# A change to a kernel

A Trainium2 kernel in Tile. Each change is traced through the code before it is run; then its result is given, and at the end why.

## The inputs

From the reference program:

~~~python
D_MODEL = 2048
BATCH = 1
SEQ = 512
DEPTH = 1
GRID_W = 64
CTX_LEN = 256
D_MIX = D_MODEL
D_S5 = D_MIX // 2
D_CONV = D_MIX - D_S5
S5_GROUP = 16
S5_GROUPS = D_S5 // S5_GROUP
S5_STATE = 64
N_DIR = 2
CONV_WIDTH = 3
D_IN = 2 * D_S5 + 4 * D_CONV
DEEPNORM_ALPHA = (2.0 * DEPTH) ** 0.25
DEEPNORM_BETA = (8.0 * DEPTH) ** -0.25
LN_EPS = 1e-6
DT_MIN = 1e-3
DT_MAX = 1e-1
kernel_name = 'hybrid_s5_shortconv_deepnorm_dit'
_drawn_inputs = setup_inputs
def setup_inputs(seed: int = 0) -> dict:
    key = jax.random.key(seed)
    ks = jax.random.split(key, 24)
    f32 = jnp.float32
    def nrm(k, shape, s):
        return s * jax.random.normal(k, shape, f32)
    s5_a = (DEPTH, N_DIR, S5_GROUPS, S5_STATE)
    s5_b = (DEPTH, N_DIR, S5_GROUPS, S5_STATE, S5_GROUP)
    s5_c = (DEPTH, N_DIR, S5_GROUPS, S5_GROUP, S5_STATE)
    n_idx = jnp.arange(S5_STATE, dtype=f32)
    return {
        'x': nrm(ks[0], (BATCH, SEQ, D_MODEL), 1.0),
        'c': nrm(ks[1], (BATCH, D_MODEL), 1.0),
        'ctx': nrm(ks[2], (BATCH, CTX_LEN, D_MODEL), 1.0),
        'c_ctx': nrm(ks[3], (D_MODEL,), 1.0),
        'w_ada': nrm(ks[4], (DEPTH, D_MODEL, 3 * D_MODEL), 0.5 * D_MODEL ** -0.5),
        'b_ada': nrm(ks[5], (DEPTH, 3 * D_MODEL), 0.02),
        'w_in': nrm(ks[6], (DEPTH, D_MODEL, D_IN), D_MODEL ** -0.5),
        's5_a_re': -0.5 + nrm(ks[7], s5_a, 0.01),
        's5_a_im': math.pi * n_idx + nrm(ks[8], s5_a, 0.01),
        's5_log_dt': jax.random.uniform(ks[9], (DEPTH, N_DIR, S5_GROUPS), f32,
                                        math.log(DT_MIN), math.log(DT_MAX)),
        's5_b_re': nrm(ks[10], s5_b, (2 * S5_GROUP) ** -0.5),
        's5_b_im': nrm(ks[11], s5_b, (2 * S5_GROUP) ** -0.5),
        's5_c_re': nrm(ks[12], s5_c, S5_STATE ** -0.5),
        's5_c_im': nrm(ks[13], s5_c, S5_STATE ** -0.5),
        's5_d': nrm(ks[14], (DEPTH, D_S5), 1.0),
        'w_glu': nrm(ks[15], (DEPTH, D_S5, D_S5), D_S5 ** -0.5),
        'b_glu': nrm(ks[16], (DEPTH, D_S5), 0.02),
        'conv_w': nrm(ks[17], (DEPTH, CONV_WIDTH, D_CONV), CONV_WIDTH ** -0.5),
        'conv_b': nrm(ks[18], (DEPTH, D_CONV), 0.02),
        'w_out': nrm(ks[19], (DEPTH, D_MIX, D_MODEL), DEEPNORM_BETA * D_MIX ** -0.5),
        'ln_g': 1.0 + nrm(ks[20], (DEPTH, D_MODEL), 0.02),
        'ln_b': nrm(ks[21], (DEPTH, D_MODEL), 0.02),
    }
def setup_inputs(seed=0):
    import zlib
    import numpy as np
    out = dict(_drawn_inputs(seed))
    spreads = {}
    factors = {'ctx': 64.0,
     'c_ctx': 64.0,
     'b_ada': 6.986,
     's5_a_re': 64.0,
     's5_a_im': 64.0,
     's5_log_dt': 64.0,
     's5_b_re': 64.0,
     's5_b_im': 64.0,
     's5_c_re': 64.0,
     's5_c_im': 64.0,
     'w_glu': 6.407,
     'b_glu': 64.0,
     'conv_b': 32.255,
     'ln_g': 8.265,
     'ln_b': 7.949}
    for name, (base, spread) in spreads.items():
        noise = np.random.default_rng([zlib.crc32(name.encode()), seed]).standard_normal(out[name].shape)
        drawn = base * np.exp(spread * noise) if base else spread * noise
        out[name] = __import__('jax').numpy.asarray(drawn.astype(out[name].dtype))
    for name, factor in factors.items():
        out[name] = (out[name] * factor).astype(out[name].dtype)
    return out
~~~

## The kernel

This version passes the check below. Parts that the changes do not touch are left out, as marked.

~~~python
import math
from contextlib import ExitStack
import concourse.bass as bass
import concourse.tile as tile
from concourse import mybir
from concourse._compat import with_exitstack
F32 = mybir.dt.float32
F32R = mybir.dt.float32r
I32 = mybir.dt.int32
AF = mybir.ActivationFunctionType
OP = mybir.AluOpType
P = 128
D = 2048
KT = 16
SEQ = 512
CTX = 256
L = 8
NCH = 64
NCX = 32
NU = NCH + NCX
NG = 64
H = 16
ALPHA = 2.0 ** 0.25
EPS = 1e-6
MAGIC = 12582912.0
class _Clock:
    def __init__(self):
        self.t = {"pe": 0.0, "dve": 0.0, "act": 0.0, "pool": 0.0, "sp": 0.0}
        self.hw = self.floor = self.bw = 0.0
        self.last = None
        self.wr, self.rd, self.who = {}, {}, {}
    @staticmethod
    def key(x):
        return getattr(x, "tensor", x).name
    def ready(self, *xs):
        return max(self.wr.get(self.key(x), 0.0) for x in xs)
    def free(self, x):
        k = self.key(x)
        return max(self.wr.get(k, 0.0), self.rd.get(k, 0.0))
class _Pool:
    def __init__(self, cm, clock):
        self._cm, self._c, self._rings, self._all = cm, clock, {}, []
    def __enter__(self):
        self._p = self._cm.__enter__()
        self._floor = self._c.floor
        return self
    def __exit__(self, *a):
        if a[0] is None:
            self._c.floor = max([self._c.floor] + [self._c.free(t) for t in self._all])
        return self._cm.__exit__(*a)
    def tile(self, shape, dt, name, tag=None, bufs=1):
        t = self._p.tile(shape, dt, name=name, tag=tag or name, bufs=bufs)
        ring = self._rings.setdefault(tag or name, [])
        ring.append(t)
        self._all.append(t)
        self._c.rd[self._c.key(t)] = self._c.free(ring.pop(0)) if len(ring) > bufs else self._floor
        return t
class _Timed:
    def __init__(self, engine, name, clock):
        self._e, self._n, self._c = engine, name, clock
# ... lines 61 to 77 left out
    def __getattr__(self, what):
        f = getattr(self._e, what)
        def call(*a, **k):
# ... lines 81 to 97 left out
            else:
                if e == "dve" and any(c.key(x) == c.last for x in ins):
                    start += 0.12
                end = start + self.cost(what, a)
# ... lines 102 to 119 left out
):
# ... lines 121 to 123 left out
    ve, ac = _Timed(nc.vector, "dve", clk), _Timed(nc.scalar, "act", clk)
    pe, gp, sp = _Timed(nc.tensor, "pe", clk), _Timed(nc.gpsimd, "pool", clk), _Timed(nc.sync, "sp", clk)
    def pool(**k):
        return _Pool(tc.tile_pool(**k), clk)
    base = ctx.enter_context(pool(name="base", bufs=1))
    dram = ctx.enter_context(tc.tile_pool(name="dram", bufs=1, space=bass.MemoryType.DRAM))
# ... lines 130 to 132 left out
    def spill(nm, shape):
        return [dram.tile(shape, F32, name=f"{nm}{i}") for i in range(8)]
# ... lines 135 to 139 left out
    def slot(name, dt=F32):
        return base.tile([P, SEQ], dt, name=name, tag="hk", bufs=32)
    def cslot(name, dt=F32):
        return hcp.tile([P, CTX], dt, name=name, tag="hc", bufs=32)
    ident = base.tile([P, P], F32, name="ident")
    ones = base.tile([P, P], F32, name="ones")
    cs = base.tile([P, KT, 32], F32, name="cs")
    ss = base.tile([P, KT, 2, 2], F32, name="ss")
    bss = base.tile([P, KT, 2], F32, name="bss")
    cvw = base.tile([P, 8, 3], F32, name="cvw")
    cvb = base.tile([P, 8], F32, name="cvb")
    bgl = base.tile([P, 8], F32, name="bgl")
    def tt(out, a, b, op, e=None):
        (e or ve).tensor_tensor(out, a, b, op=op)
    LA, SA = 7, 2
    raws, his = {}, {}
    items = []
    def pair():
        return [base.tile([P, 512], F32R, name=nm, tag=nm, bufs=3) for nm in ("whi", "wlo")]
    def add(src, consume, alloc=pair):
        items.append((src, consume, alloc))
    st = {"load": 0, "split": 0, "pos": 0}
    def load():
        j = st["load"]
        r = base.tile([P, 512], F32, name="raw", tag="raw", bufs=5)
        sp.dma_start(r, items[j][0])
        raws[j] = r
        st["load"] += 1
    def ahead(i):
        while st["load"] < min(i + LA + 1, len(items)) or st["split"] < min(i + SA + 1, len(items)):
            if st["split"] < min(i + SA + 1, st["load"]):
                j = st["split"]
                hi, lo = items[j][2]()
                r = raws.pop(j)
                ac.activation(hi, r, AF.Copy)
                tt(lo, r, hi.bitcast(F32), OP.subtract)
                his[j] = (hi, lo)
                st["split"] += 1
            else:
                load()
    gens, pend = [], []
    def later(t, fn):
        pend.append((t + 0.5, fn))
    def bg(slack=2.0):
        while True:
# ... lines 185 to 190 left out
            for g in list(gens):
                if ck["dve"] >= ck["pe"] + slack:
                    return
                try:
                    if next(g) != "stall":
                        moved = True
                        break
# ... lines 198 to 203 left out
    def until(cond):
        while not cond():
            yield "stall"
    def drain():
        while gens or pend:
            ck["pe"] += 0.5
            bg()
    def need(cond):
        while not cond():
            ck["pe"] += 0.5
            bg()
    def run_items(upto, idle=False):
        while st["pos"] < upto and (gens or pend or not idle):
            i = st["pos"]
            ahead(i)
            items[i][1](*his.pop(i))
            st["pos"] += 1
            bg()
    PW = prm.tile([P, 2, L, NG], F32, name="PW")
    MW = prm.tile([P, 2, 2, NG], F32, name="MW")
    MC = prm.tile([P, 2, 2, NG], F32, name="MC")
    MT = [prm.tile([P, 2, 2, NG], F32, name=f"MT{i}") for i in range(5)]
    dsk = prm.tile([P, 8, 2], F32, name="dsk")
    lam = prm.tile([P, 3, NG], F32, name="lam")
    eye16 = prm.tile([P, H], F32, name="eye16")
    def make_m(m, z):
        ve.tensor_copy(m[:, 0, 0], z[:, 0])
        ve.tensor_copy(m[:, 0, 1], z[:, 0])
        ve.tensor_copy(m[:, 1, 0], z[:, 1])
        ve.tensor_scalar(m[:, 1, 1], z[:, 1], -1.0, None, op0=OP.mult)
    def bc(ap, n):
        return ap.unsqueeze(1).to_broadcast([ap.shape[0], n] + list(ap.shape[1:]))
    def cmul(o, m, z, tmp):
        tt(tmp, m, bc(z, 2), OP.mult)
        tt(o, tmp[:, 0], tmp[:, 1, ::-1], OP.add)
    def s5_params(hp):
        ve.tensor_copy(eye16, ident[:, 0:H])
        for j in range(1, 4):
            tt(eye16, eye16, ident[:, 32 * j:32 * j + H], OP.add)
        are, aim, ldt = lam[:, 0], lam[:, 1], lam[:, 2]
        n = 0
        def tmp():
            nonlocal n
            n += 1
            return hp.tile([P, NG], F32, name=f"pt{n}", tag="pt", bufs=22)
        def ts(o, a, s1, s2, o1, o2=None):
            if o2 is None:
                ve.tensor_scalar(o, a, s1, None, op0=o1)
            else:
                ve.tensor_scalar(o, a, s1, s2, op0=o1, op1=o2)
        def stt(o, a, s, b, o1, o2):
            ve.scalar_tensor_tensor(o, a, s, b, op0=o1, op1=o2)
        def rnd(o, a, mul, off):
            ts(o, a, mul, off, OP.mult, OP.add)
            ts(o, o, MAGIC, None, OP.add)
            ts(o, o, MAGIC, None, OP.subtract)
        def exp(o, v):
            xc, k, r, y, m = tmp(), tmp(), tmp(), tmp(), tmp()
            ki = hp.tile([P, NG], I32, name=f"ki{n}", tag="ki", bufs=2)
            ts(xc, v, -87.0, 88.0, OP.max, OP.min)
            rnd(k, xc, 1.44269504088896341, 0.0)
            yield 0
            stt(r, k, -0.693359375, xc, OP.mult, OP.add)
            stt(r, k, 2.12194440e-4, r, OP.mult, OP.add)
            ts(y, r, 1.9875691500e-4, None, OP.mult)
            for cf in (1.3981999507e-3, 8.3334519073e-3, 4.1665795894e-2, 1.6666665459e-1, 0.5, 1.0):
                stt(y, y, cf, r, OP.add, OP.mult)
                yield 0
            ts(y, y, 1.0, None, OP.add)
            ts(k, k, 127.0, 8388608.0, OP.add, OP.mult)
            ve.tensor_copy(ki, k)
            tt(y, y, ki.bitcast(F32), OP.mult)
            ts(m, v, -87.0, None, OP.is_ge)
            tt(o, y, m, OP.mult)
        yield from until(lambda: st["pos"] > 18)
        dt, e, th = tmp(), tmp(), tmp()
        yield from exp(dt, ldt)
        yield 0
        tt(th, are, dt, OP.mult)
        yield from exp(e, th)
        yield 0
        tt(th, aim, dt, OP.mult)
        k, r, z, s, c = tmp(), tmp(), tmp(), tmp(), tmp()
        rnd(k, th, 0.636619772367581343, 0.0)
        stt(r, k, -1.5703125, th, OP.mult, OP.add)
        stt(r, k, -4.837512969970703125e-4, r, OP.mult, OP.add)
        stt(r, k, -7.54978995489188e-8, r, OP.mult, OP.add)
        tt(z, r, r, OP.mult)
        ts(s, z, -1.9515295891e-4, 8.3321608736e-3, OP.mult, OP.add)
        tt(s, s, z, OP.mult)
        stt(s, s, -1.6666654611e-1, z, OP.add, OP.mult)
        tt(s, s, r, OP.mult)
        tt(s, s, r, OP.add)
        ts(c, z, 2.443315711809948e-5, -1.388731625493765e-3, OP.mult, OP.add)
        tt(c, c, z, OP.mult)
        stt(c, c, 4.166664568298827e-2, z, OP.add, OP.mult)
        stt(c, c, -0.5, z, OP.add, OP.mult)
        ts(c, c, 1.0, None, OP.add)
        yield 0
        k2, k4, m1, m2, m3, sn, cn = (tmp() for _ in range(7))
        rnd(k2, k, 0.5, -0.25)
        stt(m1, k2, -2.0, k, OP.mult, OP.add)
        rnd(k4, k2, 0.5, -0.25)
        stt(m2, k4, -2.0, k2, OP.mult, OP.add)
        tt(m3, m1, m2, OP.mult)
        stt(m3, m3, -2.0, m1, OP.mult, OP.add)
        tt(m3, m3, m2, OP.add)
        ts(m2, m2, -2.0, 1.0, OP.mult, OP.add)
        ts(m3, m3, -2.0, 1.0, OP.mult, OP.add)
        ts(k2, m1, -1.0, 1.0, OP.mult, OP.add)
        tt(sn, s, k2, OP.mult)
        tt(k4, c, m1, OP.mult)
        tt(sn, sn, k4, OP.add)
        tt(cn, c, k2, OP.mult)
        tt(k4, s, m1, OP.mult)
        tt(cn, cn, k4, OP.add)
        tt(sn, sn, m2, OP.mult)
        tt(cn, cn, m3, OP.mult)
        yield 0
        pw = [hp.tile([P, 2, NG], F32, name=f"pw{i}", tag="pw", bufs=3) for i in range(3)]
        t4 = hp.tile([P, 2, 2, NG], F32, name="pt4")
        a1 = hp.tile([P, 2, NG], F32, name="a1")
        cf = hp.tile([P, 2, NG], F32, name="cf")
        tt(a1[:, 0], e, cn, OP.mult)
        tt(a1[:, 1], e, sn, OP.mult)
        M1 = hp.tile([P, 2, 2, NG], F32, name="M1")
        make_m(M1, a1)
        nr, dn, u1, u2 = tmp(), tmp(), tmp(), tmp()
        ts(nr, a1[:, 0], -1.0, None, OP.add)
        tt(dn, are, are, OP.mult)
        tt(u1, aim, aim, OP.mult)
        tt(dn, dn, u1, OP.add)
        ve.reciprocal(dn, dn)
        tt(u1, nr, are, OP.mult)
        tt(u2, a1[:, 1], aim, OP.mult)
        tt(u1, u1, u2, OP.add)
        tt(cf[:, 0], u1, dn, OP.mult)
        tt(u1, a1[:, 1], are, OP.mult)
        tt(u2, nr, aim, OP.mult)
        tt(u1, u1, u2, OP.subtract)
        tt(cf[:, 1], u1, dn, OP.mult)
        make_m(MC, cf)
        yield 0
        cmul(pw[2], M1, cf, t4)
        make_m(MW, pw[2])
        yield 0
        cur = pw[0]
        ve.memset(cur[:, 0], 1.0)
        ve.memset(cur[:, 1], 0.0)
        for i in range(8):
            gp.tensor_copy(PW[0:64, :, 7 - i, :], cur[0:64])
            gp.tensor_copy(PW[64:128, :, i, :], cur[64:128])
            if i == 0:
                cur = a1
            else:
                nx = pw[1 + i % 2]
                cmul(nx, M1, cur, t4)
                cur = nx
            yield 0
        for i in range(5):
            make_m(MT[i], cur)
            if i < 4:
                nx = pw[1 + i % 2]
                cmul(nx, MT[i], cur, t4)
                cur = nx
            yield 0
    def head():
        with pool(name="head", bufs=1) as hp, \
                pool(name="hps", bufs=1, space=bass.MemoryType.PSUM) as ps:
            c2 = hp.tile([P, KT, 2], F32, name="c2")
            sp.dma_start(c2, c2_in)
            jp = hp.tile([P, P], I32, name="jp")
            gp.iota(jp, pattern=[[1, P]], base=0, channel_multiplier=-1)
            ve.tensor_scalar(ident, jp, 0.0, None, op0=OP.is_equal)
            gp.memset(ones, 1.0)
            gp.memset(cs, 0.0)
            ac.activation(cs[:, :, 0:2], c2, AF.Silu)
            xt = {}
            def load_x(q):
                t = hp.tile([P, D], F32, name="xt", tag="wa", bufs=7)
                if q == 0:
                    for f in range(4):
                        sp.dma_start(t[:, f * 512:(f + 1) * 512], x_in[0:P, f * 512:(f + 1) * 512])
                    xt[q] = t
                    return
                sp.dma_start(t, x_in[q * P:(q + 1) * P] if q < 4 else ctx_in[(q - 4) * P:(q - 3) * P])
                xt[q] = t
            def load_ada(k, hf):
                t = hp.tile([P, D], F32, name="wa", tag="wa", bufs=7)
                (ac if k + hf == 0 else gp).dma_start(t, wada_ss[k, hf])
                return t.rearrange("p (k c) -> p k c", k=8)
            epst = hp.tile([P, 1], F32, name="epst")
            ve.memset(epst, EPS)
            ev = 0
            order = [(k, hf) for k in range(KT) for hf in range(2)]
            wa = {}
            nload = 0
            def ada_ahead(n):
                nonlocal nload
                while nload < min(n, len(order)):
                    wa[order[nload]] = load_ada(*order[nload])
                    nload += 1
            for q in range(6):
                load_x(q)
            acc = [ps.tile([P, 512], F32, name=f"acc{i}") for i in range(6)]
            aps = ps.tile([P, 512], F32, name="aps")
            cps = ps.tile([P, 512], F32, name="cps")
            for k in range(KT):
                if k < 14:
                    xl[k], xc[k] = slot("xl"), cslot("xc")
                else:
                    xl[k] = hp.tile([P, SEQ], F32, name=f"xl{k}")
                    xc[k] = hp.tile([P, CTX], F32, name=f"xc{k}")
            sts, rss = {}, {}
            def stats(q):
                stt = hp.tile([P, 4, 6], F32, name="bst", tag="bst", bufs=2)
                mv = hp.tile([P, 2], F32, name="mv", tag="mv", bufs=3)
                for f in range(4):
                    ve.bn_stats(stt[:, f], xt[q][:, f * 512:(f + 1) * 512])
                    yield
                ve.bn_aggr(mv, stt)
                sts[q] = mv
                rss[q] = rstd_a(hp, mv[:, 1:2], epst)
                yield
            def norm(q):
                t = xt[q]
                yield from rstd_b(rss[q], sts[q][:, 1:2])
                ve.tensor_scalar(t, t, sts[q][:, 0:1], rss[q][:, 3:4], op0=OP.subtract, op1=OP.mult)
            def turn(q):
                t = xt[q]
                for k4 in range(4):
                    b = acc[(4 * q + k4) % 6]
                    for k in range(4):
                        kk = k4 * 4 + k
                        pe.transpose(b[:, k * P:(k + 1) * P], t[:, kk * P:(kk + 1) * P], ident)
                    for k in range(4):
                        kk = k4 * 4 + k
                        dst = xl[kk][:, q * P:(q + 1) * P] if q < 4 else xc[kk][:, (q - 4) * P:(q - 3) * P]
                        ac.activation(dst, b[:, k * P:(k + 1) * P], AF.Copy)
            def ada(k, hf):
                w = wa.pop((k, hf))
                for j in range(8):
                    pe.matmul(aps[32 * (j % 4):32 * (j % 4) + 32, 0:256], cs[:, hf * 8 + j], w[:, j],
                              start=hf == 0 and j < 4, stop=hf == 1 and j > 3)
                ada_ahead(2 * k + hf + 8)
            def do_k(k, whi, wlo, ms):
                lh, ll, ch, cl = hhi[k], hlo[k], chi[k], clo[k]
                for m in ms:
                    wh, wl = whi[:, m * P:(m + 1) * P], wlo[:, m * P:(m + 1) * P]
                    la = acc[m]
                    ca = acc[4 + m // 2][:, (m % 2) * 256:(m % 2) * 256 + 256]
                    for n_, (w, a, b) in enumerate(((wh, lh, ch), (wh, ll, cl), (wl, lh, ch))):
                        first, last = k == 0 and n_ == 0, k == KT - 1 and n_ == 2
                        pe.matmul(la, w, a, start=first, stop=last)
                        pe.matmul(ca, w, b, start=first and m % 2 == 0, stop=last and m % 2 == 1,
                                  skip_group_check=True)
            hbox["do_k"] = do_k
            def combine(k):
                part = hp.tile([P, 256], F32, name="part", tag="part", bufs=2)
                ac.activation(part, aps[:, 0:256], AF.Copy)
                yield
                for f in range(2):
                    pe.transpose(cps[:, f * P:(f + 1) * P], part[:, f * P:(f + 1) * P], ident)
                s = ss[:, k]
                p4 = cps[:, 0:256].rearrange("p (f j m) -> p f m j", f=2, j=4)[:, :, 0:2]
                ve.tensor_reduce(s, p4, op=OP.add, axis=mybir.AxisListType.X)
                tt(s, s, bss[:, k].unsqueeze(2).to_broadcast([P, 2, 2]), OP.add)
                ve.tensor_scalar(s[:, 1], s[:, 1], 1.0, None, op0=OP.add)
                yield
            def modulate(k):
                hhi[k], hlo[k] = slot("hhi", F32R), slot("hlo", F32R)
                chi[k], clo[k] = cslot("chi", F32R), cslot("clo", F32R)
                for m, x, hi, lo in ((0, xl, hhi, hlo), (1, xc, chi, clo)):
                    sh, sc = ss[:, k, 0, m:m + 1], ss[:, k, 1, m:m + 1]
                    ac.activation(hi[k], x[k], AF.Identity, scale=sc, bias=sh)
                    ve.tensor_scalar(x[k], x[k], sc, sh, op0=OP.mult, op1=OP.add)
                    tt(lo[k], x[k], hi[k].bitcast(F32), OP.subtract)
            for _ in stats(0):
                pass
            ada_ahead(1)
            for q in range(6):
                todo = [norm(q)] + ([stats(q + 1)] if q < 5 else [])
                if q == 0:
                    for _ in todo.pop(0):
                        pass
                while todo:
                    for g in list(todo):
                        try:
                            next(g)
                        except StopIteration:
                            todo.remove(g)
                if q == 0:
                    ada_ahead(4)
                    sp.dma_start(bss, b_ss)
                    sp.dma_start(cvw, cv_w)
                    sp.dma_start(cvb, cv_b)
                    sp.dma_start(bgl, b_glu)
                    sp.dma_start(lam, lam_in)
                    sp.dma_start(dsk, dsk_in)
                if q == 5:
                    ada(0, 0)
                    ada(0, 1)
                    c = combine(0)
                    next(c)
                turn(q)
                if q == 2:
                    for _ in range(4):
                        load()
            halves = [(k, ms) for k in range(KT) for ms in ((0, 1), (2, 3))]
            pos = 0
            def half():
                nonlocal pos
                k, ms = halves[pos]
                ahead(k)
                do_k(k, *his[k], ms)
                pos += 1
                if ms[0] == 2:
                    his.pop(k)
                    st["pos"] += 1
                bg()
            for k in range(KT):
                if k > 0:
                    ada(k, 0)
                    if k > 1:
                        half()
                    ada(k, 1)
                    c = combine(k)
                    next(c)
                if k > 1:
                    half()
                if k == 0:
                    ahead(0)
                next(c)
                modulate(k)
            while pos < len(halves):
                half()
            drain()
            for m in range(4):
                put_u(m, acc[m], acc[4 + m // 2][:, (m % 2) * 256:(m % 2) * 256 + 256],
                      hp.tile([P, D], F32, name="ut", tag="wa", bufs=7))
    def rstd_a(pool, var, epst):
        sd = pool.tile([P, 4], F32, name="sd", tag="sd", bufs=3)
        ac.activation(sd[:, 0:1], var, AF.Sqrt, bias=epst)
        return sd
    def rstd_b(sd, var):
        ve.reciprocal(sd[:, 1:2], sd[:, 0:1])
        yield
        ve.tensor_scalar(sd[:, 2:3], var, EPS, sd[:, 1:2], op0=OP.add, op1=OP.mult)
        yield
        tt(sd[:, 2:3], sd[:, 2:3], sd[:, 1:2], OP.mult)
        yield
        ve.tensor_scalar(sd[:, 2:3], sd[:, 2:3], -0.5, 1.5, op0=OP.mult, op1=OP.add)
        yield
        tt(sd[:, 3:4], sd[:, 2:3], sd[:, 1:2], OP.mult)
        yield
    def put_u(m, lat, cx, t):
        t = t[:, :L * NU].rearrange("p (s c) -> p s c", s=L)
        ac.activation(t[:, :, 0:NCH], lat.rearrange("p (s c) -> p s c", s=L), AF.Copy)
        ve.tensor_copy(t[:, :, NCH:NU], cx.rearrange("p (s c) -> p s c", s=L))
        ac.dma_start(Ud[m].rearrange("s p c -> p s c"), t)
    hbox, OB = {}, {}
    for k in range(KT):
        add(w_u[k], None)
    for m in range(4, 8):
        box = {}
        for pc in range(4):
            def f(whi, wlo, m=m, pc=pc, box=box):
                if pc == 0:
                    box["l"], box["c"] = bank(), bank()
                mm3(box["l"], whi, wlo, pc * 4, 4, hhi, hlo, KT)
                mm3(box["c"][:, :CTX], whi, wlo, pc * 4, 4, chi, clo, KT)
                if pc == 3:
                    put_u(m, box["l"], box["c"][:, :CTX], cvp.tile([P, L * NU], F32, name="ut", tag="cvs"))
            add(w_m[m - 4, pc], f)
    def conv_items(i, idx):
        box = {}
        def fin(w, ps):
            if w == 0:
                v = cvp.tile([P, 512], F32, name="cvv", tag="cvv", bufs=2)
                ac.activation(v, ps, AF.Copy)
                box["v"] = v
            elif w == 1:
                s = cvp.tile([P, L * NU], F32, name="cvs", tag="cvs")[:, 0:640].rearrange("p (b c) -> p b c", c=NCH)
                box["s"] = s
                tt(s[:, 1:9], ps.rearrange("p (s c) -> p s c", s=L), box["v"].rearrange("p (s c) -> p s c", s=L), OP.mult)
                b0 = s[:, 0].rearrange("p (r c) -> p r c", c=8)
                b9 = s[:, 9].rearrange("p (r c) -> p r c", c=8)
                b1 = s[:, 1].rearrange("p (r c) -> p r c", c=8)
                b8 = s[:, 8].rearrange("p (r c) -> p r c", c=8)
                gp.memset(b0[:, :, 0:1], 0.0)
                gp.memset(b9[:, :, 7:8], 0.0)
                gp.tensor_copy(b0[:, :, 1:8], b8[:, :, 0:7])
                gp.tensor_copy(b9[:, :, 0:7], b1[:, :, 1:8])
                cv = cvp.tile([P, 512], F32, name="cvt", tag="cvt", bufs=2)
                box["cv"] = cv
                c3 = cv.rearrange("p (s c) -> p s c", s=L)
                ac.activation(c3, s[:, 1:9], AF.Identity, scale=cvw[:, i, 1:2], bias=cvb[:, i:i + 1])
                ve.scalar_tensor_tensor(c3, s[:, 0:8], cvw[:, i, 0:1], c3, op0=OP.mult, op1=OP.add)
                ve.scalar_tensor_tensor(c3, s[:, 2:10], cvw[:, i, 2:3], c3, op0=OP.mult, op1=OP.add)
            elif w == 2:
                tt(box["cv"], ps, box["cv"], OP.mult)
            else:
                z = cvp.tile([P, 512], F32, name="cvv", tag="cvv", bufs=2)
                ac.activation(z, ps, AF.Silu)
                cv = box["cv"]
                tt(cv, cv, z, OP.mult)
                later(clk.ready(cv), lambda: sp.dma_start(Od[i], cv))
        for w in range(4):
            for pc in range(4):
                def f(whi, wlo, w=w, pc=pc):
                    if pc == 0:
                        box["p"] = bank()
                    mm3(box["p"], whi, wlo, pc * 4, 4, hhi, hlo, KT)
                    if pc == 3:
                        fin(w, box["p"])
                add(w_m[idx + w, pc], f)
    for i in range(8):
        conv_items(i, 4 + 4 * i)
    box_z, box_g = {}, {}
    def z_items(m):
        for pc in range(4):
            def f(whi, wlo, pc=pc):
                if pc == 0:
                    box_z[m] = bank()
                mm3(box_z[m], whi, wlo, pc * 4, 4, hhi, hlo, KT)
                if pc == 3:
                    z = cvp.tile([P, 512], F32, name="cvv", tag="cvv", bufs=2)
                    ac.activation(z, box_z[m], AF.Silu)
                    later(clk.ready(z), lambda: sp.dma_start(Zd[m], z))
            add(w_m[36 + m, pc], f)
    def glu_items(m):
        for pc in range(2):
            def f(whi, wlo, pc=pc):
                if pc == 0:
                    box_g[m] = bank()
                    if m == 0:
                        need(lambda: 7 in OB["Glo"])
                    for n in ((0, 1) if m == 0 else (m + 1,) if m < 7 else ()):
                        OB["load_z"](n)
                    OB["load_oc"](m)
                mm3(box_g[m], whi, wlo, pc * 4, 4, OB["Ghi"], OB["Glo"], 8)
                if pc == 1:
                    sg = cvp.tile([P, 512], F32, name="cvt", tag="cvt", bufs=2)
                    ac.activation(sg, box_g[m], AF.Sigmoid, bias=bgl[:, m:m + 1])
                    t = cvp.tile([P, 512], F32, name="cvv", tag="cvv", bufs=2)
                    tt(t, OB["Ghi"][m].bitcast(F32), OB["Glo"][m].bitcast(F32), OP.add)
                    tt(t, t, sg, OP.mult)
                    tt(t, t, OB["zs"].pop(m), OP.mult)
                    ac.activation(OB["OSh"][m], t, AF.Copy)
                    tt(OB["OSl"][m], t, OB["OSh"][m].bitcast(F32), OP.subtract)
            add(w_glu[m, pc], f)
    for m in range(8):
        if m == 7:
            n_conv_a = len(items)
        z_items(m)
    for m in range(8):
        glu_items(m)
    n_in = len(items)
    kept, waiting = {}, set()
    def out_piece(k, b, q, box, whi, wlo):
        oh, ol = (OB["OSh"][k], OB["OSl"][k]) if k < 8 else (OB["OCh"][k - 8], OB["OCl"][k - 8])
        if k == 0:
            box[q] = bank(("mm", "bg")[b % 2])
        c = slice(q * P, (q + 1) * P)
        pe.matmul(box[q], oh[:, c], whi, start=k == 0, stop=False, skip_group_check=True)
        pe.matmul(box[q], oh[:, c], wlo, start=False, stop=False, skip_group_check=True)
        pe.matmul(box[q], ol[:, c], whi, start=False, stop=k == KT - 1, skip_group_check=True)
    for b in range(4):
        box = {}
        for k in range(KT):
            def f(whi, wlo, k=k, b=b, qs=range(4 if b < 3 else 2), box=box):
                if b == 3:
                    kept[k] = (whi, wlo)
                for q in qs:
                    out_piece(k, b, q, box, whi, wlo)
                if b == 0 and k < 8:
                    OB["oc_split"](k)
                if b < 3 and k % 2:
                    n = 8 * b + k // 2
                    OB["load_r"](n) if n < 16 else OB["load_ln"](n - 16)
                if k == KT - 1:
                    need(lambda: b in OB["gate_done"])
                    for q in qs:
                        waiting.add((q, b))
                        gens.append(OB['epi'](q, b, box[q]))
                        if b == 3:
                            gens.append(OB['final'](q))
            add(w_out[b, k], f, pair if b < 3 else lambda k=k: OB["keep"](k))
    head()
    cvp = ctx.enter_context(pool(name="cvp", bufs=1))
    mps = ctx.enter_context(pool(name="mps", bufs=1, space=bass.MemoryType.PSUM, reuse_waits="tile"))
    def mm3(o, whi, wlo, k0, nk, hi, lo, kt):
        for j in range(nk):
            k = k0 + j
            wh, wl = whi[:, j * P:(j + 1) * P], wlo[:, j * P:(j + 1) * P]
            for n_, (w, a) in enumerate(((wh, hi), (wh, lo), (wl, hi))):
                pe.matmul(o, w, a[k], start=k == 0 and n_ == 0, stop=k == kt - 1 and n_ == 2, skip_group_check=True)
    def bank(tag="mm", bufs=4):
        return mps.tile([P, 512], F32, name=tag, tag=tag, bufs=bufs)
    pp_cm = pool(name="pp", bufs=1, side="right")
    pp = pp_cm.__enter__()
    gens.append(s5_params(pp))
    run_items(32)
    drain()
    pp_cm.__exit__(None, None, None)
    hc_cm.__exit__(None, None, None)
    v_cm = pool(name="vst", bufs=1, side="right")
    V = v_cm.__enter__().tile([P, 65, 2, NG], F32, name="vst")
    s5_cm = pool(name="s5", bufs=1, side="right")
    s5 = s5_cm.__enter__()
    def flat(name, tag, n, bufs=1, size=None):
        return s5.tile([P, size or n], F32, name=name, tag=tag, bufs=bufs)[:, :n]
    def b_bar(i, raw, mul):
        t4 = flat("bt4", "t2", 512, size=1024).rearrange("p (w r g h) -> p w r g h", w=2, r=2, g=8)
        b4 = s5.tile([P, 2, 8, H], F32, name="bb", tag="bb")
        cmul4(b4, mul, raw, t4, i)
        return b4
    def cmul4(o, m, z, t4, i):
        for w in range(2):
            tt(t4[:, w], m[:, w, :, 8 * i:8 * i + 8].unsqueeze(3).to_broadcast([P, 2, 8, H]), z, OP.mult)
        tt(o, t4[:, 0], t4[:, 1, ::-1], OP.add)
    def load_uu(i):
        u = s5.tile([P, 8, NU], F32, name="uu", tag="uu", bufs=2)
        gp.dma_start(u, Ud[i].rearrange("s (h g) c -> (s h) g c", g=8))
        return u
    def load_par(src, i, nm):
        t = s5.tile([P] + list(src.shape[2:]), F32, name=nm, tag=nm, bufs=2 if nm == "cr" else 1)
        gp.dma_start(t, src[:, i])
        return t
    def outer(pw, i, terms, o, t1, op):
        def pz(r, z):
            a = pw[:, r, :, 8 * i:8 * i + 8].rearrange("p s g -> p g s").unsqueeze(3).to_broadcast([P, 8, L, H])
            return a, z.unsqueeze(2).to_broadcast([P, 8, L, H])
        tt(o, *pz(*terms[0]), OP.mult)
        yield 0
        tt(t1, *pz(*terms[1]), OP.mult)
        yield 0
        tt(o, o, t1, op)
        yield 0
    def tab(nm, tag):
        return flat(nm, tag, 1024).rearrange("p (g s h) -> p g s h", g=8, s=L)
    t_done, w_done, k_done, y_done, g_done = set(), set(), set(), set(), set()
    marks = {"tree": 1e9, "scan": False}
    def phase_w():
# ... lines 748 to 750 left out
        def turn(i, wr, wi):
            pbs = []
            for q in range(4):
                pb = bank("bg", 4)
                for g in range(2):
                    for r, w in enumerate((wr, wi)):
                        pe.transpose(pb[:, (2 * g + r) * P:(2 * g + r + 1) * P],
                                     w[:, 2 * q + g].rearrange("p s h -> p (s h)"), ident)
                pbs.append(pb)
            later(ck["pe"], lambda: t_done.add(i))
            later(clk.ready(*pbs), lambda: turn_out(i, pbs))
        def turn_out(i, pbs):
            wt = [flat("wt", t, 1024).rearrange("p (g c) -> p g c", g=8) for t in ("t8a", "t8b")]
            for q, pb in enumerate(pbs):
                p4 = pb.rearrange("p (g r c) -> p r g c", g=2, r=2)
                for r in range(2):
                    ac.activation(wt[r][:, 2 * q:2 * q + 2], p4[:, r], AF.Copy)
            wts[i] = wt
            later(clk.ready(*wt, uu[i]), lambda: states(i))
# ... lines 770 to 782 left out
        def states_out(i, pbs):
            cv = flat("cv", f"q{i % 2}", 512, size=1024).rearrange("p (c r g) -> p c r g", r=2, g=8)
            for q, p4 in enumerate(pbs):
                g0 = 8 * i + 2 * q
                vo = V[:, 1:65, :, g0:g0 + 2].rearrange("p c r g -> p g r c")
                co = cv[:, :, :, 2 * q:2 * q + 2].rearrange("p c r g -> p g r c")
                ac.activation(vo[0:64], p4[0:64, :, :, 0:NCH], AF.Copy)
                ac.activation(vo[64:128, :, :, ::-1], p4[64:128, :, :, 0:NCH], AF.Copy)
                ac.activation(co[0:64], p4[0:64, :, :, NCH:NU], AF.Copy)
                ac.activation(co[64:128, :, :, ::-1], p4[64:128, :, :, NCH:NU], AF.Copy)
            n = NCX
            cur = cv
# ... lines 795 to 830 left out
    def phase_scan():
        yield from until(lambda: ck["pe"] > marks["tree"])
        for c in range(64):
            ts = []
            for hf in range(2):
                g = slice(32 * hf, 32 * hf + 32)
                t4 = s5.tile([P, 2, 2, 32], F32, name=f"sc{hf}", tag=f"sc{hf}", bufs=2)
# ... lines 838 to 845 left out
    def phase_y():
        yield from until(lambda: ck["pe"] > marks["tree"])
        br, cr = {}, {}
        def prefetch(i):
            br[i] = load_par(bt_in, i, "br")
            cr[i] = load_par(ct_in, i, "cr")
        prefetch(0)
        PV = [flat(f"pv{d}", f"t9{'ab'[d]}", 1024).rearrange("p (r l g) -> p r l g", r=2, l=L) for d in range(2)]
        for d in range(2):
            for h in range(2):
                src = PW[64 * d:64 * d + 64]
                ac.activation(PV[d][64 * h:64 * h + 64], src[:, :, ::-1] , AF.Copy)
        bfw = []
        for i in range(2):
            bfw.append([s5.tile([P, 144], F32, name=f"{nm}{i}", tag=f"{nm}{i}") for nm in ("bf", "bw")])
# ... lines 861 to 863 left out
        def kern(i, vr, vi, bf, bw):
            kp = bank("bg", 4)
            k5 = kp[:, 0:480].rearrange("p (q c) -> p q c", q=2)
            for q in range(2):
                for part, (v, lw) in enumerate(((vr, bf), (vi, bw))):
                    for j in range(4):
                        g = 4 * q + j
                        o = k5[32 * j:32 * j + 32, q, 112 - 112 * part:240 - 112 * part]
                        pe.matmul(o, lw[:, g * H:g * H + 32], v[:, g].rearrange("p s h -> p (s h)"),
                                  start=q + part == 0, stop=q + part == 2, skip_group_check=True)
            later(ck["pe"], lambda: k_done.add(i))
            later(clk.ready(k5), lambda: kern_out(i, k5, vr, vi))
        def kern_out(i, k5, vr, vi):
            ks = flat("ks", "q2", 480, size=512).rearrange("p (q c) -> p q c", q=2)
            ac.activation(ks, k5, AF.Copy)
            for q in range(2):
                ve.scalar_tensor_tensor(ks[:, q, 112:128], eye16, dsk[:, i, q:q + 1], k5[:, q, 112:128],
                                        op0=OP.mult, op1=OP.add)
            ac.dma_start(Kd[i].rearrange("q p c -> p q c"), ks)
            later(clk.ready(Kd[i]), lambda: gens.insert(0, kern_in(i, vr, vi)))
        def kern_in(i, vr, vi):
# ... lines 885 to 895 left out
            for r in range(2):
                for d in range(2):
                    o = hxx[64 * r:64 * r + 64, d]
                    ac.activation(o[:, :, ::-1] if d else o, V[64 * d:64 * d + 64, 0:64, r, gs].rearrange("p c g -> p g c"),
                                  AF.Copy)
            later(clk.ready(tl, uu, hxx), lambda: outp(i, vr, vi, tl, uu, hxx))
        def outp(i, vr, vi, tl, uu, hxx):
            yp = bank("bg", 4)
            for g in range(8):
                o = yp[64 * (g % 2):64 * (g % 2) + 64, 128 * (g // 2):128 * (g // 2) + 128]
                ops = [(hxx[:, r, g], v[:, g].rearrange("p s h -> p (s h)")) for r, v in enumerate((vr, vi))]
                for n, (w, a) in enumerate(ops + [(uu[:, g, 0:NCH], tl[:, g])]):
                    pe.matmul(o, w, a, start=g < 2 and n == 0, stop=g > 5 and n == 2, skip_group_check=True)
            later(clk.ready(yp), lambda: y_out(i, yp))
            later(ck["pe"], lambda: y_done.add(i))
        def y_out(i, yp):
            if i > 0 and i - 1 not in g_done:
                later(ck["pe"] + 0.5, lambda: y_out(i, yp))
                return
            ys = flat("ys", "q3", 512)
            ac.activation(ys, yp, AF.Copy)
            later(clk.ready(ys), lambda: y_turn(i, ys))
        def y_turn(i, ys):
            yt = bank("bg", 4)
            for q in range(4):
                pe.transpose(yt[:, q * P:(q + 1) * P], ys[:, q * P:(q + 1) * P], ident)
            ud = flat("ud", "q3", 512)
            def fin():
                ac.activation(ud, yt, AF.Gelu_apprx_tanh)
                ac.dma_start(Gd[i], ud.rearrange("p (g c) -> p g c", g=8))
                g_done.add(i)
            later(clk.ready(yt), fin)
# ... lines 928 to 956 left out
    OSh = [ep.tile([P, SEQ], F32R, name=f"OSh{i}") for i in range(8)]
    OSl = [ep.tile([P, SEQ], F32R, name=f"OSl{i}") for i in range(8)]
    gate = ep.tile([P, D], F32, name="gate")
    def gslot(name):
        return ep.tile([P, SEQ], F32R, name=name, tag="gs", bufs=16)
    Ghi, Glo = {}, {}
    def g_load():
        ts = {}
        def ld(i):
            t = ep.tile([P, SEQ], F32, name="graw", tag="graw", bufs=2)
            sp.dma_start(t, Gd[i].rearrange("(t h) g c -> (h g) t c", t=L))
            ts[i] = (t, clk.ready(t))
# ... lines 969 to 971 left out
        for i in range(8):
            t, when = ts[i]
            yield from until(lambda: ck["pe"] > when)
            Ghi[i], Glo[i] = gslot("ghi"), gslot("glo")
            ac.activation(Ghi[i], t, AF.Copy)
            tt(Glo[i], t, Ghi[i].bitcast(F32), OP.subtract)
            if i + 2 < 8:
# ... lines 979 to 981 left out
    def gate_bg():
        ws = {}
        def ld(n):
            if n < 64:
                ws[n] = ep.tile([P, 512], F32, name="gw", tag="wk", bufs=12)
                gp.dma_start(ws[n], wada_g[n // 16, :, n % 16])
        yield from until(lambda: 7 in Glo and ck["pe"] >= clk.ready(Glo[7]))
        sp.dma_start(gate, bass.AP(tensor=b_g.tensor, offset=b_g.offset, ap=[[0, P], [1, D]]))
        for n in range(8):
            ld(n)
        for b in range(4):
            acc = ep.tile([P, 512], F32, name="gacc", tag="gacc")
            for k in range(KT):
# ... lines 995 to 1001 left out
                yield 0
            yield from until(lambda: ck["pe"] >= clk.ready(acc) + 2.0 and not waiting)
            p = (st["pos"] - n_in) // KT
            pb = bank("bg" if p < 0 else ("bg", "mm")[p % 2])
# ... lines 1006 to 1011 left out
    def keep(k):
        def one(h):
            n = 2 * k + h
            if n < 12:
                return ep.tile([P, 512], F32R, name="wk", tag="wk", bufs=12)
            if n < 20:
                return slot("wk", F32R)
            if n < 26:
                tag, p = (("graw", ep), ("zs", ep), ("cvv", cvp))[(n - 20) // 2]
                return p.tile([P, 512], F32R, name="wk", tag=tag, bufs=2)
            return base.tile([P, 512], F32R, name="wk", tag=("whi", "wlo")[h], bufs=3)
        return one(0), one(1)
    def load_z(m):
        zs[m] = ep.tile([P, SEQ], F32, name="zs", tag="zs", bufs=2)
        sp.dma_start(zs[m], Zd[m])
    def load_oc(m):
        OC[m] = slot("oc")
        sp.dma_start(OC[m], Od[m])
# ... lines 1030 to 1032 left out
    def oc_split(i):
        OCh[i], OCl[i] = gslot("och"), gslot("ocl")
        ac.activation(OCh[i], OC[i], AF.Copy)
        tt(OCl[i], OC[i], OCh[i].bitcast(F32), OP.subtract)
    run_items(n_in)
    R, lg, lb = {}, [], []
    def load_r(n):
        b, q = divmod(n, 4)
        R[q, b] = slot("res")
        sp.dma_start(R[q, b], x_in[q * P:(q + 1) * P, b * 512:(b + 1) * 512])
    def load_ln(n):
        lst, src = ((lg, ln_g), (lb, ln_b))[n % 2]
        b = n // 2
        t = slot("lnp")
        sp.dma_start(t, bass.AP(tensor=src.tensor, offset=src.offset + b * 512, ap=[[0, P], [1, 512]]))
        lst.append(t)
    bst = cvp.tile([P, 4, 4, 6], F32, name="obst")
    epst = cvp.tile([P, 1], F32, name="oeps")
    ve.memset(epst, EPS)
    def epi(q, b, ps):
        sl = slice(b * 512, (b + 1) * 512)
        t = cvp.tile([P, 512], F32, name="ept", tag="cvt", bufs=2)
        tt(t, ps, gate[:, sl], OP.mult)
        waiting.discard((q, b))
        yield 0
        ve.scalar_tensor_tensor(R[q, b], R[q, b], ALPHA, t, op0=OP.mult, op1=OP.add)
        ve.bn_stats(bst[:, q, b], R[q, b])
        yield 0
    def final(q):
        mv = cvp.tile([P, 2], F32, name="omv", tag="omv", bufs=2)
# ... lines 1063 to 1065 left out
        for _ in rstd_b(sd, mv[:, 1:2]):
            pass
        rs = sd[:, 3:4]
        nb = cvp.tile([P, 1], F32, name="onb", tag="onb", bufs=2)
# ... lines 1070 to 1096 left out
    def wtile(w, n):
        k, m = w.shape
        return asc(w.reshape(k // (P * n), n, P, m // P, P).transpose(3, 0, 2, 1, 4)).reshape(m // P, k // (P * n), P, n * P)
# ... lines 1100 to 1104 left out
    def hg(a, axis):
        a = np.moveaxis(a, axis, -1)
        a = a.reshape(a.shape[:-1] + (8, 8, H)).swapaxes(-1, -2).reshape(a.shape)
        return np.moveaxis(a, -1, axis)
# ... lines 1109 to 1120 left out
    def bpar(re, im, perm):
        t = np.stack([re[0], im[0]]).transpose(perm)
        return asc(t.reshape(P, 2, 8, 8, H).transpose(0, 2, 1, 3, 4))
# ... lines 1124 to 1150 left out
def kernel(**inputs):
# ... lines 1152 to 1158 left out
    for name, a in _layout(inputs).items():
        arrays[f"in_{name}_dram"] = a
        args.append(nc.dram_tensor(f"in_{name}_dram", a.shape, _mybir.dt.from_np(a.dtype), kind="ExternalInput").ap())
    args.append(nc.dram_tensor("out_0_dram", (SEQ, D), _mybir.dt.float32, kind="ExternalOutput").ap())
# ... lines 1163 to 1168 left out
~~~

## The check

Each version is built for the chip and then run in the instruction-level simulator with its race detector on. The run must end, and the outputs must be finite and agree with the reference within bounds. A version can fail by a data race, a semaphore race, a deadlock, NaN or inf, wrong values, a read of memory that it has not written, or a refusal by the build. The simulator fills memory that was never written with NaN and refuses most reads of bytes that still belong to an earlier tile. Tile gives a tile its slot at its first write; tiles of one tag take their slots in the order in which the code first writes them, while other ready work may be reordered; a deadlock over slots is found when the kernel is built.

## Change 1, to the kernel above

~~~diff
--- before.py
+++ after.py
@@ -405,6 +405,8 @@
                     nload += 1
             for q in range(6):
                 load_x(q)
+            for _ in range(3):
+                load()
             acc = [ps.tile([P, 512], F32, name=f"acc{i}") for i in range(6)]
             aps = ps.tile([P, 512], F32, name="aps")
             cps = ps.tile([P, 512], F32, name="cps")
@@ -439,7 +441,10 @@
                     for k in range(4):
                         kk = k4 * 4 + k
                         dst = xl[kk][:, q * P:(q + 1) * P] if q < 4 else xc[kk][:, (q - 4) * P:(q - 3) * P]
-                        ac.activation(dst, b[:, k * P:(k + 1) * P], AF.Copy)
+                        if q == 5 and k % 2:
+                            ve.tensor_copy(dst, b[:, k * P:(k + 1) * P])
+                        else:
+                            ac.activation(dst, b[:, k * P:(k + 1) * P], AF.Copy)
             def ada(k, hf):
                 w = wa.pop((k, hf))
                 for j in range(8):
@@ -500,15 +505,16 @@
                     sp.dma_start(bgl, b_glu)
                     sp.dma_start(lam, lam_in)
                     sp.dma_start(dsk, dsk_in)
-                if q == 5:
+                if q == 4:
                     ada(0, 0)
                     ada(0, 1)
                     c = combine(0)
                     next(c)
+                if q == 5:
+                    next(c)
                 turn(q)
-                if q == 2:
-                    for _ in range(4):
-                        load()
+                if q == 5:
+                    ahead(0)
             halves = [(k, ms) for k in range(KT) for ms in ((0, 1), (2, 3))]
             pos = 0
             def half():
@@ -531,9 +537,7 @@
                     next(c)
                 if k > 1:
                     half()
-                if k == 0:
-                    ahead(0)
-                next(c)
+                    next(c)
                 modulate(k)
             while pos < len(halves):
                 half()
~~~

### Trace

**Step 1. The hunks, in order.**
- Hunk 1: three `load()` calls after the `load_x` loop. Tag `raw` (5 bufs), sync queue, `st["load"]`.
- Hunk 2: in `turn(5)`, odd `k` evacuates `acc` banks by `ve.tensor_copy` instead of ScalarE, into `xc[kk][:, 128:256]`.
- Hunk 3: `ada(0, 0)`, `ada(0, 1)`, `combine(0)` and its first `next(c)` move from q = 5 to q = 4. Its second `next(c)` moves to q = 5, before `turn(5)`. The four loads at q = 2 go, and `ahead(0)` comes after `turn(5)`. Tiles: `wa`, `aps`, `cps`, `part`, `ss[:, 0]`.
- Hunk 4: in the `k` loop, `if k == 0: ahead(0)` goes, and `next(c)` moves in from 16 to 20 spaces, so it stands under `if k > 1:`. Tiles: `cps`, `ss[:, k]`.

**Step 2. Hunk 1, the early loads.** Do items exist, and do slots suffice? The `add(w_u[k], None)` loop runs before `head()`, so `items[0..2]` exist. Three raws take 3 of 5 slots. Later `ahead(0)` wants `load >= 8` and `split >= 3`. With load = 3 and split = 0 the first branch runs three times: j = 0, 1, 2 are split into three `whi`/`wlo` pairs out of 3 bufs. Then split = 3 meets its bound and `load()` runs for j = 3..7. Loads 3 and 4 take the last two raw slots, and 5, 6, 7 take those of raws 0, 1, 2, whose last readers (`ac.activation(hi, r, ...)` and `tt(lo, r, ...)`) are already written above. No slot waits on later code.

The next split, j = 3, is asked for by `ahead(1)`. That is called from `half()` at pos = 2, after `his.pop(0)` and after both `do_k(0, ...)` halves. Its pair slot is therefore freed by matmuls that come earlier. The rings close.

**Step 3. Hunk 2, the VectorE copies.** For q = 5 the source is a 128-column fp32 slice of a PSUM bank and the destination is an fp32 SBUF slice. One PSUM tensor input is legal for VectorE, and the output lies in SBUF. ScalarE and VectorE now read the same bank, though, and the Trainium skill's PSUM page says that two engines in one bank and quadrant collide even when both read. Is anything ordering them? Both accesses are to the same tile `b`, and Tile serialises any two engines on one bank within a tensor. That closes the collision. Coverage: k = 0, 2 go by ScalarE and k = 1, 3 by VectorE, so all four columns of each group are copied.

**Step 4. Hunk 3, the `wa` ring at q = 4.** The tag has 7 bufs. Tiles x0..x5 take six, and wa0 (from `ada_ahead(1)`) the seventh. wa1, wa2, wa3 (from `ada_ahead(4)`) follow x0, x1, x2. At q = 4, `ada(0, 0)` pops wa0 and then calls `ada_ahead(8)`, which writes wa4..wa7. `ada(0, 1)` calls `ada_ahead(9)`, which writes wa8.

Could wa5 and wa6, written in code before `turn(4)` and `turn(5)`, hold up those turns? They are gpsimd DMAs waiting for free `wa` slots. `turn(4)` needs `xt[4]`, `ident` and `acc`. `norm(5)` and `stats(5)` run on VectorE and ScalarE with `xt[5]`. None reads wa4 or later or issues on gpsimd, and none asks for a new `wa` slot. The matmuls of `ada(0, *)` use wa0 and wa1, the latter needing only `turn(0)`. No cycle arises.

**Step 5. Hunk 3, `combine(0)`.** At q = 4 `cs` has been written by the Silu and both halves of `aps` are accumulated before `part` is copied. At q = 5 the second `next(c)` transposes `part` into `cps` and reduces into `ss[:, 0]`. It then adds `bss[:, 0]`, loaded at q = 0. `c` is still the `combine(0)` generator. So `ss[:, 0]` is complete before `modulate(0)`.

**Step 6. Hunk 4, k = 0.** `k > 0` and `k > 1` are both false, so `modulate(0)` runs at once. The removed `next(c)` was done at q = 5, and the removed `ahead(0)` also ran after `turn(5)`. This trip closes.

**Step 7. Hunk 4, k = 1.** The block under `if k > 0:` runs `ada(1, 0)`, skips `half()`, runs `ada(1, 1)`, binds `c = combine(1)` and calls `next(c)` once. That first step ends at the `yield` after `ac.activation(part, aps[:, 0:256], AF.Copy)`. Then `if k > 1:` is false, so the second `next(c)` is skipped with `half()`. `modulate(1)` follows directly.

Who writes `ss[:, 1]` before then? The only writers are in the second step of `combine(k)`: `ve.tensor_reduce(s, p4, ...)`, the `tt` with `bss`, and the `+ 1.0`, all with `s = ss[:, k]`. `ss` has no memset, and `combine(0)` covers `ss[:, 0]` alone. `modulate(1)` reads `ss[:, 1, 0, 0:1]` and `ss[:, 1, 1, 0:1]` as bias and scale in `ac.activation(hi[k], x[k], AF.Identity, scale=sc, bias=sh)`. Those bytes were never written.

**Step 8. Does a later trip mend it?** At k = 2, `c = combine(2)` replaces the suspended generator, so the rest of `combine(1)` is never emitted. For k = 2, 7 and 15 `if k > 1:` is true, both steps run, and `ss[:, k]` is written before `modulate(k)`. Only k = 1 is left out, on every schedule, since this is decided when the Python runs. The unwritten shift and scale would pass through `hhi[1]`, `hlo[1]`, `chi[1]` and `clo[1]` into every `do_k(1, ...)` sum, hence into the outputs.

**Step 9. Weighing.** The raw ring, the mixed evacuation and the `wa` ring hold. The certain fault is the read of `ss[:, 1]` in `modulate(1)`. It is first a read of unwritten bytes. The bytes hold NaN, because `ss` lies in the long-lived `base` pool and unwritten memory is filled with NaN. The forecast is a failure by reading memory never written.

Verdict before the run: it reads memory that it has not written, or goes out of bounds (chance of passing: 2 in 100).

### Result

The version read memory that it had not written, or went out of bounds.

~~~text
RuntimeError: Attempt to read data for sbuf tensor ss_111 (id: 9) accessed memory that's uninitialized
~~~

## Trying a fix

Step 7 found this. `ss_111` is the tile `ss`; at k = 1 `modulate(1)` reads `ss[:, 1]`, unwritten because `next(c)` stands under `if k > 1:`. The second step of `combine(k)` must run for every k above 0, after the optional `half()`.

~~~diff
--- before.py
+++ after.py
@@ -538,4 +538,5 @@
                 if k > 1:
                     half()
+                if k > 0:
                     next(c)
                 modulate(k)
~~~

Every `ss[:, k]` is now complete before `modulate(k)`: k = 0 by the `next(c)` at q = 5, the others in the loop. Each generator is advanced exactly twice, so no `StopIteration` arises. The patch adds no tile and restores the order for k from 1 on. What remains is a fault in the early loads, the moved `ada(0, ...)` or the split evacuation that the first error hid; the rings close on recount, so a pass is likely. Chance of passing: 92 in 100.

The patched version passed the check.

The run confirms the cause: with the second step back at k = 1 the version passes in the simulator; it was not run on a chip. The patch cures the fault by emitting the missing writers of `ss[:, 1]`, and gives up no part of the change. An unguarded `next(c)` would not do, since `combine(0)` has already taken both steps. The early loads, split evacuation and moved steps passed only together; none was tested alone.

## Why change 1 failed

The rule that decides the case is the stated check's: no read of unwritten memory. Before the change, `next(c)` stood outside both guards and ran on every trip ahead of `modulate(k)`.

A chip would be harmed (not run). By the code, shift and scale for k = 1 would be whatever bytes lie there, and they enter every sum through `do_k(1, ...)`.

The trace in hindsight. The forecast was right. Step 7 decided it, and step 8 rightly limits the fault to k = 1. Recounted: loads 3 to 7 with 5 raw slots and three splits; wa0 in the seventh `wa` slot; `ada_ahead(8)` and `ada_ahead(9)` reaching wa7 and wa8; 16 copies at q = 5, half on each engine. The patched version keeps the early loads, the VectorE copies and the move to q = 4 and q = 5, so the doubts closed in steps 2 to 5 are settled for the simulator only.

To carry over. When a change moves a resumption of a generator out of a loop or under another guard, count the `next()` calls for each trip, above all a trip where a neighbouring guard such as `if k > 1:` is false, and check that each read slice still has its writer.
